# A change to a kernel

A Trainium2 kernel in raw Bass. Each change is traced through the code before it is run; then its result is given, and at the end why.

## The inputs

From the reference program:

~~~python
D_MODEL = 1024
BATCH = 1
SEQ = 512
DEPTH = 2
DEC_BATCH = 8
DEC_SEQ = 1
PAST_LEN = 4096
PAGE_SIZE = 128
MLA_HEADS = 8
Q_RANK = 384
KV_RANK = 256
NOPE_DIM = 64
ROPE_DIM = 32
V_DIM = 64
MLA_WIDTH = MLA_HEADS * V_DIM
ROPE_THETA = 10000.0
Q_BLOCK = 128
GMLP_GROUPS = 8
GMLP_CHUNK = 128
GMLP_WIDTH = 512
GMLP_GDIM = GMLP_WIDTH // GMLP_GROUPS
GLA_HEADS = 4
GLA_DK = 64
GLA_DV = 128
GLA_KW = GLA_HEADS * GLA_DK
GLA_VW = GLA_HEADS * GLA_DV
GLA_GATE_RANK = 16
GLA_TAU = 16.0
GLA_CHUNK = 64
N_BRANCH = 3
D_FF = ((8 * D_MODEL // 3 + 255) // 256) * 256
IN_SPLITS = (Q_RANK, KV_RANK, ROPE_DIM, GMLP_WIDTH, GMLP_WIDTH, GLA_KW, GLA_KW, GLA_VW,
             GLA_GATE_RANK, GLA_VW, N_BRANCH * D_MODEL)
D_IN = sum(IN_SPLITS)
kernel_name = 'hybrid_mla_gmlp_gla_decoder_step'
~~~

The reference program's inputs, by name, type and shape:

~~~text
x_prompt: float32 [1, 512, 1024]
x_sample: float32 [8, 1, 1024]
cache_ckv: float32 [2, 320, 128, 256]
cache_krope: float32 [2, 320, 128, 32]
state_gla: float32 [2, 8, 4, 64, 128]
page_table: int32 [8, 32]
g_mix: float32 [2, 1024]
w_in: float32 [2, 1024, 6320]
g_q: float32 [2, 384]
w_uq: float32 [2, 384, 8, 96]
g_kv: float32 [2, 256]
w_uk: float32 [2, 256, 8, 64]
w_uv: float32 [2, 256, 8, 64]
g_v: float32 [2, 512]
b_v: float32 [2, 512]
w_s: float32 [2, 8, 128, 128]
b_s: float32 [2, 8, 128]
w_a2: float32 [2, 16, 256]
b_a: float32 [2, 256]
g_gla: float32 [2, 128]
w_pa: float32 [2, 512, 1024]
w_pb: float32 [2, 512, 1024]
w_pc: float32 [2, 512, 1024]
w_o: float32 [2, 1024, 1024]
g_ffn: float32 [2, 1024]
w_gu: float32 [2, 1024, 5632]
w_down: float32 [2, 2816, 1024]
g_final: float32 [1024]
~~~

## The kernel

This version passes the check below. Parts that the changes do not touch are left out, as marked.

~~~python
import numpy as np
from contextlib import ExitStack
import concourse.bass as bass
from concourse import mybir
F32, F32R, BF16, I32 = mybir.dt.float32, mybir.dt.float32r, mybir.dt.bfloat16, mybir.dt.int32
ALU, ACT, AX = mybir.AluOpType, mybir.ActivationFunctionType, mybir.AxisListType
D, TP, TS, DEPTH, DEC = 1024, 512, 8, 2, 8
T, HT = TP + TS, (TP + TS) // 2
KD = D // 128
PAGE, NPG = 128, 32
H, QR, KVR, NOPE, ROPE = 8, 384, 256, 64, 32
GW, GH, GV = 512, 4, 128
# ... lines 13 to 21 left out
G_MIX, G_Q, G_KV, G_V, B_V, B_A, G_GLA, G_FFN, G_FIN = 0, 8, 11, 13, 17, 21, 23, 24, 32
# ... lines 23 to 153 left out
    def mark(self, key, event=None, by=1):
        sem = self.sem(key)
        self.count[key] += by
        self.last = (key, self.count[key])
        if event is not None:
            assert (self.layer, event) not in self.at, event
            self.at[self.layer, event] = self.last
        return sem, by
    def same(self, event, other):
        self.at[self.layer, event] = self.at[self.layer, other]
    def upto(self, event):
        if not self.known:
            return self.sem("x_loaded"), 16
        key, value = self.known[self.layer, event] if (self.layer, event) in self.known else self.known[-1, event]
        return self.sem(key), value
    def own(self):
        key, value = self.last or ("x_loaded", 0)
        return self.sem(key), value
def plan():
    groups, slabs, narrow = ["n1"], [], set()
    def lin(*names):
        for n in names:
            groups.append(n)
            slabs.append((n, n))
# ... lines 178 to 194 left out
    for h in range(8):
# ... lines 196 to 200 left out
        if h in PROMPT_FILLERS:
            lin(PROMPT_FILLERS[h])
        else:
            groups.extend({4: ["bm"], 5: ["ql"], 7: ["bv", "Sn"]}[h])
        groups.append(f"pt{h}b")
        if h % 2 == 0 and h < 6:
            key((h + 2) // 2)
        if h + 3 < 8:
            lin(f"q{h + 3}")
    groups.append("o7")
    wide = len(groups)
    for n, name in enumerate(KEY_FILLERS):
        lin(name)
# ... lines 214 to 219 left out
    lin("g10")
    groups.extend(["pn", "pt0n", "O"])
    for c in range(8):
        if c < 7:
            groups.append(f"pt{c + 1}n")
        if c == 2:
            groups.append("bb")
        lin(f"P1{c}")
        if c < 7:
            lin(f"g1{c + 1}")
    narrow.update(groups[wide:])
    groups.extend(["Vt0", "Vt1", "D0", "D1"])
    lin("g00")
    groups.append("Ot")
    between = (["g01", "oh", "Ks0"], ["P00", "Us0"], ["g02", "Ks1", "os0"], ["P01", "Us1"], ["g03", "os1"], ["P02"], ["g04"])
    for n, names in enumerate(between):
        groups.extend([f"L{2 * n}", f"L{2 * n + 1}"])
        for name in names:
            (lin if name[0] in "gP" else groups.append)(name)
    groups.extend(["Kt0", "Kt1"])
    lin("P03")
    groups.extend(["U0", "U1"])
    lin("g05")
    groups.append("oc0")
    lin("P04")
    groups.append("oc1")
    lin("g06")
    groups.extend(["no00", "no01"])
    lin("P05", "g07")
    groups.extend(["no10", "no11"])
    lin("P06", "P07", "g20", "g21")
    for m in range(8):
# ... lines 252 to 267 stand in the diff
    if g in fixed:
        return fixed[g]
    if len(g) == 2 and g[1].isdigit():
        return {"v": [3, 4], "u": [3, 4], "q": [6, 7], "k": [2], "o": [5]}.get(g[0])
    if len(g) == 3 and g[0] == "s" and g[1].isdigit():
        return {"a": [0, 1], "b": [2]}[g[2]]
    if g[:2] == "pt" and g[3] in "ab":
        return {"a": [6, 7], "b": [5]}[g[3]]
    return None
def places(groups, narrow):
    at, before, held, turn = {}, {}, {}, 0
    for g in groups:
        if prompt_banks(g):
            banks = prompt_banks(g)
        elif g[0] == "K" and g[1].isdigit():
            banks = [6 + int(g[1:]) % 2]
        elif g == "O":
            banks = [7]
        elif g[:2] == "pt" and g[3:] == "n":
            banks = [6]
        elif g in ("n1", "n2", "nx", "D0") or (g[0] == "L" and int(g[1:]) % 2 == 0):
            banks = [6, 7]
        elif g in ("mx1", "mx3"):
            banks = [at[f"mx{int(g[2]) - 1}"] + 1]
        elif g[:2] in ("wo", "dn"):
            banks = [2 * (int(g[2]) % 3), 2 * (int(g[2]) % 3) + 1]
        elif g in narrow:
# ... lines 295 to 300 left out
        before[g] = sorted({held[b] for b in banks if b in held}, key=groups.index)
        held.update({b: g for b in banks})
    return at, before
def last_read(g):
    if g in ("v01", "v23") or (g[0] == "k" and g[1].isdigit()) or (g[0] == "o" and g[1:].isdigit()) \
            or (g[:2] == "pt" and g[3] in "ab"):
        return f"lo {g}"
    if g[0] == "q" and g[1:].isdigit():
        return f"y {g}"
    if g[0] == "s" and g[1].isdigit():
        return f"exp {g[1]}"
# ... lines 312 to 318 stand in the diff
def trunk(nc, a, known):
    groups, slabs, narrow = plan()
    first_bank, before = places(groups, narrow)
    si = {n: i for i, (n, _) in enumerate(slabs)}
    stack = ExitStack()
    with stack:
        S = Signals(nc, stack, known)
        mark, upto, own = S.mark, S.upto, S.own
# ... lines 327 to 335 left out
        xT = sb("xT", [128, KD, T])
        hh, hl = sb("hh", [128, KD, T], F32R), sb("hl", [128, KD, T], F32R)
# ... lines 338 to 343 left out
        sq = [sb(f"sq{i}", [128, T]) for i in range(2)]
        yr = [sb(f"yr{i}", [128, T]) for i in range(2)]
        var_at = cursor[0]
        var, rs0, rs = sb("var", [128, T]), sb("rs0", [128, T]), sb("rs", [128, T])
        ones_at = cursor[0]
        ones, ident = sb("ones", [128, 128]), sb("ident", [128, 128])
        identb, negb = sb("identb", [128, 128], BF16), sb("negb", [128, 128], BF16)
        lev = sb("lev", [128, 6, 32])
        gn = sb("gn", [128, 40])
# ... lines 353 to 356 left out
        vf, uf = xT[:, 0:4, :], xT[:, 4:8, :]
# ... lines 358 to 455 left out
        S0, S1 = sb("S0", [128, DEC, 128]), sb("S1", [128, DEC, 128])
# ... lines 457 to 480 left out
        fsig = [sb(f"fsig{i}", [128, T]) for i in range(2)]
        assert top[0] <= nc.sbuf_usable_end, (top[0], nc.sbuf_usable_end)
        PS = stack.enter_context(nc.psum_tensor("PS", [128, 8, 512], F32))
        def bank(g, b=0):
            return PS[:, first_bank[g] + b, :]
        def pair(g, n=HT):
            s = first_bank[g]
            return PS[:, s:s + 2, 0:n]
        def halves(ap):
            return ap.rearrange("p (a b) -> p a b", a=2)
# ... lines 491 to 513 left out
        def _(dve):
# ... lines 515 to 517 left out
            def weights(i):
                while split[0] <= min(i + AHEAD, len(slabs) - 1):
                    k = split[0]
                    n = slab_columns(slabs[k][0])
                    s = k % RAW_RING
                    dve.wait_ge(*upto(f"whi {k}"))
                    dve.tensor_tensor(wl[s][:, 0:n], raw[s][:, 0:n], wh[k % W_RING][:, 0:n].bitcast(F32), ALU.subtract).then_inc(*mark("w_low_ready", f"wlo {k}"))
                    split[0] += 1
            def lo(name, pieces):
                dve.wait_ge(*upto(f"hi {name}"))
                for n, (dst, src, high) in enumerate(pieces):
                    ins = dve.tensor_tensor(dst, src, high.bitcast(F32), ALU.subtract)
                    if n == len(pieces) - 1:
                        ins.then_inc(*mark("low_ready", f"lo {name}"))
            def rsqrt(c, width, eps):
                if c != "n1":
                    dve.wait_ge(*upto(f"pe {c}"))
                dve.wait_ge(*own())
                dve.tensor_scalar(halves(var[:, :]), pair(c), 1.0 / width, eps, ALU.mult, ALU.add).then_inc(*mark("var_ready", f"free {c}"))
                dve.wait_ge(*upto(f"rs0 {c}"))
                dve.wait_ge(*own())
                dve.tensor_tensor(rs[:, :], rs0[:, :], rs0[:, :], ALU.mult).then_inc(*mark("dve_step"))
                dve.wait_ge(*own())
                dve.scalar_tensor_tensor(rs[:, :], rs[:, :], -0.5, var[:, :], ALU.mult, ALU.mult).then_inc(*mark("dve_step"))
                dve.wait_ge(*own())
                dve.scalar_tensor_tensor(rs[:, :], rs[:, :], 1.5, rs0[:, :], ALU.add, ALU.mult).then_inc(*mark("dve_step"))
                dve.wait_ge(*own())
            ycount = [0]
            def ynext():
                ycount[0] += 1
                return yr[(ycount[0] - 1) % 2]
            def normed(n, src, gain, dh, dl, prefix, place=None):
                pend = []
                for k in range(n):
                    y = place(k) if place else ynext()[:, :]
                    if k < 2:
                        dve.wait_ge(*own())
                    else:
                        dve.wait_ge(*upto(f"lo {prefix}{k - 2}"))
                    dve.scalar_tensor_tensor(y, src(k), gn[:, gain + k:gain + k + 1], rs[:, :], ALU.mult, ALU.mult).then_inc(*mark("value_ready", f"y {prefix}{k}"))
                    pend.append((k, y))
                    if len(pend) == 2:
                        kk, yy = pend.pop(0)
                        lo(f"{prefix}{kk}", [(dl[:, kk, :], yy, dh[:, kk, :])])
                for kk, yy in pend:
                    lo(f"{prefix}{kk}", [(dl[:, kk, :], yy, dh[:, kk, :])])
# ... lines 564 to 583 left out
            for l in range(DEPTH):
# ... lines 585 to 605 left out
                dve.tensor_tensor(krot[:, :], krt[:, :], krot[:, :], ALU.add).then_inc(*mark("value_ready", "krot"))
# ... lines 607 to 628 left out
                    dve.tensor_tensor(halves(y[:, :]), pair(f"q{h}"), halves(rot[:, e, :]), ALU.mult).then_inc(*mark("value_ready", f"y q{h}"))
# ... lines 630 to 646 left out
                    dve.tensor_reduce(mx[e][:, 1:2], bank(f"s{h}b")[:, 0:256], AX.X, ALU.max).then_inc(*mark("dve_step"))
                    dve.wait_ge(*own())
                    dve.tensor_scalar(nmx[e][:, :], mx[e][:, :], -SC, None, ALU.mult).then_inc(*mark("value_ready", f"nmx {h}"))
# ... lines 650 to 674 left out
                        ins = dve.scalar_tensor_tensor(halves(vf[:, i, :]), pair("bm"), -1.0 / GW, halves(vf[:, i, :]),
                                                       ALU.mult, ALU.add)
# ... lines 677 to 723 left out
                dve.tensor_tensor(wsT[:, :, :], wsT[:, :, :], tri[:, :].unsqueeze(1).broadcast_to([128, 8, 128]), ALU.mult).then_inc(*mark("value_ready", "wsT"))
# ... lines 725 to 742 left out
                        dve.tensor_scalar(y[:, TP:T], vf[:, i, TP:T], w00[:, i:i + 1], bsb[:, i, 0:1], ALU.mult, ALU.add).then_inc(*mark("dve_step"))
# ... lines 744 to 749 left out
                        dve.tensor_tensor(y[:, :], y[:, :], uf[:, i, :], ALU.mult).then_inc(*mark("value_ready", f"y hb{i}"))
# ... lines 751 to 770 left out
                dve.tensor_reduce(mxs[:, 8:9], sn8[:, :], AX.X, ALU.max).then_inc(*mark("dve_step"))
                dve.wait_ge(*own())
                dve.wait_ge(*upto("max K7"))
                dve.tensor_reduce(nms[:, 0:1], mxs[:, :], AX.X, ALU.max).then_inc(*mark("dve_step"))
                dve.wait_ge(*own())
                dve.tensor_scalar(nms[:, 1:2], nms[:, 0:1], -SC, None, ALU.mult).then_inc(*mark("value_ready", "nms"))
# ... lines 777 to 786 left out
                        dve.tensor_tensor(macc[:, m, :], macc[:, m, :], gtmp[:, :], ALU.add).then_inc(*mark("dve_step"))
# ... lines 788 to 802 left out
                        dve.tensor_tensor(dv[:, :, 1, :], bv[:, :, 1, :], ref, ALU.subtract).then_inc(*mark("value_ready", f"D {i}"))
# ... lines 804 to 830 left out
                        dve.tensor_tensor(zsm[:, 0, :], zsm[:, 0, :], zsm[:, 1, :], ALU.subtract).then_inc(*mark("value_ready", "lf"))
# ... lines 832 to 853 left out
                dve.tensor_reduce(rec[:, 0:1], lc[:, :], AX.X, ALU.add).then_inc(*mark("dve_step"))
                dve.wait_ge(*own())
                dve.reciprocal(rec[:, 1:2], rec[:, 0:1]).then_inc(*mark("dve_step"))
                dve.wait_ge(*own())
                dve.tensor_scalar(rec[:, 2:4], newm[:, 8:10], rec[:, 1:2], None, ALU.mult).then_inc(*mark("dve_step"))
                dve.wait_ge(*own())
                dve.wait_ge(*upto("pe O"))
                dve.tensor_scalar(Oacc[:, :], bank("O")[:, 0:256], rec[:, 2:3], None, ALU.mult).then_inc(*mark("dve_step"))
                dve.wait_ge(*own())
                dve.scalar_tensor_tensor(Oacc[:, :], bank("O")[:, 256:512], rec[:, 3:4], Oacc[:, :], ALU.mult, ALU.add).then_inc(*mark("dve_evac", "free O"))
# ... lines 864 to 872 left out
                def sample_keys(p):
# ... lines 874 to 882 left out
                    ins.then_inc(*mark("value_ready", f"Vsel {p}"))
                def sample_state(p):
                    dve.wait_ge(*upto(f"S0 {p}"))
                    dve.wait_ge(*upto(f"pe Us{p}"))
                    if p:
                        dve.wait_ge(*upto("out S1 0"))
# ... lines 889 to 894 left out
                def near(i):
                    p, n = i % 2, i // 2
                    dve.wait_ge(*upto(f"pe L{i}"))
                    dve.wait_ge(*upto(f"free L{i - 2}" if n else f"free D{p}"))
                    dve.copy_predicated(ATd[p][:, :, :, :], lev[:, n, :].bitcast(I32).unsqueeze(1).unsqueeze(1).broadcast_to([128, 2, 4, 32]),
                                        pair(f"L{i}", 128).rearrange("p a (c t) -> p a c t", c=4)).then_inc(*mark("dve_evac", f"free L{i}"))
# ... lines 901 to 904 left out
                for p in range(2):
                    dve.wait_ge(*upto(f"pe D{p}"))
                    dve.tensor_tensor(ATd[p][:, :, :, :], pair(f"D{p}", 128).rearrange("p a (c t) -> p a c t", c=4),
                                      lev[:, 5, :].unsqueeze(1).unsqueeze(1).broadcast_to([128, 2, 4, 32]), ALU.mult).then_inc(*mark("dve_evac", f"free D{p}"))
                weights(si["g00"])
                evac("Ot", OT[:, :, :].rearrange("p a b -> p (a b)"), bank("Ot")[:, 0:256])
                for n in range(7):
# ... lines 912 to 931 left out
                    elif n == 4:
                        for p in range(2):
                            ins = dve.memset(ATs[p][:, :, :, :], 0.0)
                        ins.then_inc(*mark("value_ready", "AT empty"))
# ... lines 936 to 943 left out
                for p in range(2):
                    Sall = Salls[p]
                    dve.memset(Sall[:, 0, :], 0.0).then_inc(*mark("dve_step"))
                    dve.wait_ge(*upto("ebl"))
                    dve.wait_ge(*upto(f"pe U{p}"))
                    for c in range(4):
                        dve.wait_ge(*own())
                        ins = dve.scalar_tensor_tensor(Sall[:, c + 1, :], Sall[:, c, :], ebl[:, p, c:c + 1],
                                                       bank(f"U{p}")[:, 128 * c:128 * c + 128], ALU.mult, ALU.add)
                        if c < 3:
                            ins.then_inc(*mark("dve_step"))
                    ins.then_inc(*mark("dve_evac", f"free U{p}"))
                def heads(p):
                    for e in range(2):
                        rsqrt(f"no{p}{e}", GV, 1e-6)
                        y = ynext()
                        dve.wait_ge(*own())
                        dve.scalar_tensor_tensor(y[:, :], gvs[p][:, e, :], gn[:, G_GLA:G_GLA + 1], rs[:, :], ALU.mult, ALU.mult).then_inc(*mark("dve_step"))
                        dve.wait_ge(*own())
                        dve.tensor_tensor(y[:, :], y[:, :], sgs[p][:, e, :], ALU.mult).then_inc(*mark("value_ready", f"y hc{p}{e}"))
                        k = 2 * p + e
                        lo(f"hc{p}{e}", [(brl[2][:, k, :], y[:, :], brh[2][:, k, :])])
# ... lines 966 to 976 left out
                prev = None
                for m in range(8):
                    y = ynext()
                    weights(si[f"P2{m}"])
                    merged(2, m)
                    dve.tensor_tensor(y[:, :], macc[:, m, :], gtmp[:, :], ALU.add).then_inc(*mark("value_ready", f"y mix{m}"))
                    if m < 6:
                        weights(si[f"g2{m + 2}"])
                    if prev is not None:
                        lo(f"mix{m - 1}", [(ml[:, m - 1, :], prev[:, :], mh[:, m - 1, :])])
# ... lines 987 to 1015 stand in the diff
                dve.sem_inc(S.sem("layer_end"), 1)
                dve.wait_ge(S.sem("layer_end"), 5 * l + 5)
            S.last = None
            dve.tensor_scalar(halves(var[:, :]), PS[:, 6:8, 0:HT], 1.0 / D, 1e-6, ALU.mult, ALU.add).then_inc(*mark("end_var"))
            dve.wait_ge(S.sem("end_rs0"), 1)
            dve.tensor_tensor(rs[:, :], rs0[:, :], rs0[:, :], ALU.mult).then_inc(S.sem("end_step"), 1)
            dve.wait_ge(S.sem("end_step"), 1)
            dve.scalar_tensor_tensor(rs[:, :], rs[:, :], -0.5, var[:, :], ALU.mult, ALU.mult).then_inc(S.sem("end_step"), 1)
            dve.wait_ge(S.sem("end_step"), 2)
            dve.scalar_tensor_tensor(rs[:, :], rs[:, :], 1.5, rs0[:, :], ALU.add, ALU.mult).then_inc(S.sem("end_step"), 1)
            dve.wait_ge(S.sem("end_step"), 3)
            for k in range(8):
                dve.scalar_tensor_tensor(xT[:, k, :], xT[:, k, :], gn[:, G_FIN + k:G_FIN + k + 1], rs[:, :],
                                         ALU.mult, ALU.mult).then_inc(S.sem("end_y"), 1)
        @block.scalar
        def _(act):
# ... lines 1032 to 1038 left out
            def weights(i):
                while split[0] <= min(i + AHEAD, len(slabs) - 1):
                    k = split[0]
                    act.wait_ge(*upto(f"raw {k}"))
                    if k >= W_RING:
                        wait_slab_used(act, "act", k - W_RING)
                    n = slab_columns(slabs[k][0])
                    act.activation(wh[k % W_RING][:, 0:n], raw[k % RAW_RING][:, 0:n], ACT.Copy).then_inc(*mark("w_high_ready", f"whi {k}"))
                    split[0] += 1
                    load(k + RAW_RING - W_RING, l)
            nsq = [0]
            def square(src, halved=False):
                i = nsq[0]
                if i >= 2:
                    act.wait_ge(*upto(f"sq used {i - 2}"))
                act.activation(halves(sq[i % 2][:, :]) if halved else sq[i % 2][:, :], src, ACT.Square).then_inc(*mark("square_ready", f"sq {i}"))
                nsq[0] += 1
            def hi(name, pieces, after):
                for e in after:
                    act.wait_ge(*upto(e))
                for n, (dst, src) in enumerate(pieces):
                    ins = act.activation(dst, src, ACT.Copy)
                    if n == len(pieces) - 1:
                        ins.then_inc(*mark("high_ready", f"hi {name}"))
            def rs_guess(c):
                act.wait_ge(*upto(f"free {c}"))
                act.activation(rs0[:, :], var[:, :], ACT.Abs_reciprocal_sqrt).then_inc(*mark("rs0_ready", f"rs0 {c}"))
            ycount = [0]
            def ynext():
                ycount[0] += 1
                return yr[(ycount[0] - 1) % 2]
            def hi_normed(n, dh, prefix, place=None):
                for k in range(n):
                    y = place(k) if place else ynext()[:, :]
                    hi(f"{prefix}{k}", [(dh[:, k, :], y)], [f"y {prefix}{k}"])
            act.wait_ge(*upto("x in"))
            act.wait_ge(*upto("negb"))
            for k in range(8):
                if k >= 2:
                    act.wait_ge(*upto(f"first square used {k - 2}"))
                act.activation(sq[k % 2][:, :], xT[:, k, :], ACT.Square).then_inc(*mark("first_squares", f"first square {k}"))
            act.wait_ge(*upto("pe first sum"))
            S.last = None
            for l in range(DEPTH):
# ... lines 1083 to 1088 left out
                def low_rank(n, dst):
# ... lines 1090 to 1092 left out
                    act.activation(halves(dst), pair(n), ACT.Copy).then_inc(*mark("act_evac", f"free {n}"))
# ... lines 1094 to 1116 left out
                def exps(h):
# ... lines 1118 to 1127 left out
                    ins.then_inc(*mark("act_evac", f"exp {h}"))
# ... lines 1129 to 1137 left out
                def branch_b(name):
# ... lines 1139 to 1141 left out
                    act.activation(halves(dst), pair(name), ACT.Copy).then_inc(*mark("act_evac", f"free {name}"))
                act.wait_ge(*upto("x kept"))
                act.wait_ge(*upto("lo h7"))
# ... lines 1145 to 1189 left out
                def branch_c(name):
# ... lines 1191 to 1202 left out
                    else:
                        act.activation(halves(sgs[p][:, int(name[3]), :]), pair(name), ACT.Silu).then_inc(*mark("act_evac", f"free {name}"))
# ... lines 1205 to 1214 left out
                act.activation(sn8[:, :], sn8[:, :], ACT.Exp, bias=nms[:, 1:2], scale=SC, accum_out=lc[:, 8:9]).then_inc(*mark("act_evac", "exps n"))
                for c in range(8):
                    act.activation(scs[:, 512 * c:512 * c + 512], scs[:, 512 * c:512 * c + 512], ACT.Exp, bias=nms[:, 1:2], scale=SC,
                                   accum_out=lc[:, c:c + 1]).then_inc(*mark("act_evac", f"exps {c}"))
# ... lines 1219 to 1221 left out
                act.activation(stok[:, :, :].rearrange("p (a c) d -> p a (c d)", a=2), pair("at", 512), ACT.Abs).then_inc(*mark("act_evac", "free at"))
                act.wait_ge(*upto("zmin s"))
                act.activation(zsm[:, 1, :], bank("as")[:, 0:16], ACT.Abs).then_inc(*mark("act_evac", "free as"))
                for tile, scale, func, bias in ((stok, -1.0, ACT.Exp, 0.0), (stok, 1.0, ACT.Ln, one1[:, :])):
                    act.wait_ge(*own())
                    act.activation(tile[:, :, :], tile[:, :, :], func, bias=bias, scale=scale)
                    act.activation(zsm[:, 1, :], zsm[:, 1, :], func, bias=bias, scale=scale).then_inc(*mark("act_step", "softplus" if func == ACT.Ln else None))
                gate(1, 0)
                def decays(i):
                    p = i % 2
                    if i < 16:
                        act.wait_ge(*upto(f"D {i}"))
                        act.activation(dds[i % 3][:, :], dds[i % 3][:, :], ACT.Exp).then_inc(*mark("act_evac", f"E {i}"))
                    else:
                        act.wait_ge(*upto(f"z {i - 3}"))
                        act.activation(dds[i % 3][:, :], bts[p][:, :], ACT.Exp).then_inc(*mark("act_evac", f"E {i}"))
                for c in range(8):
                    weights(si[f"P1{c}"])
                    if c == 2:
# ... lines 1241 to 1243 left out
                        ins.then_inc(*mark("act_evac", "free bb"))
# ... lines 1245 to 1252 left out
                    if c == 7:
                        act.activation(efs[:, :, :], zsm[:, 0, :].rearrange("p (a b) -> p a b", a=2), ACT.Exp, scale=1.0 / 16.0)
                        for p in range(2):
                            act.activation(ebl[:, p, :], bts[p][:, 127:TP:128], ACT.Exp).then_inc(*mark("act_step", "ebl" if p else None))
                        for i in (5, 6):
                            decays(i)
                def far(i):
# ... lines 1260 to 1268 left out
                    ins.then_inc(*mark("act_evac", f"free L{i}"))
                def collected(p):
# ... lines 1271 to 1274 left out
                    ins.then_inc(*mark("act_step", f"near {p}"))
                def sample_read(p):
# ... lines 1277 to 1279 left out
                    ins.then_inc(*mark("act_evac", f"free os{p}"))
                def outputs(p):
# ... lines 1282 to 1284 left out
                    ins.then_inc(*mark("act_evac", f"free oc{p}"))
                def heads(p):
# ... lines 1287 to 1289 left out
                    for e in range(2):
                        rs_guess(f"no{p}{e}")
                        y = ynext()
                        if (p, e) == (0, 0):
                            act.wait_ge(*upto("out smp"))
                            act.wait_ge(*upto("out S1 1"))
                        hi(f"hc{p}{e}", [(brh[2][:, 2 * p + e, :], y[:, :])], [f"y hc{p}{e}"])
                for p in range(2):
                    act.wait_ge(*upto(f"pe Vt{p}"))
                    act.activation(Vts[p][:, :, :, :].rearrange("p (a c) v w -> p a (c v w)", a=2), pair(f"Vt{p}", 512), ACT.Copy).then_inc(*mark("act_evac", f"free Vt{p}"))
                gate(0, 0)
                for n in range(7):
# ... lines 1302 to 1304 left out
                    if n == 0:
                        gate(0, 1)
                        act.wait_ge(*upto("ha back"))
                        hi("ysm", [(brh[0][:, :, TP:T], ysm[:, :, :])], ["free oh"])
                    elif n == 1:
                        weights(si["P00"])
                    elif n == 2:
                        gate(0, 2)
                        sample_read(0)
                    elif n == 3:
                        weights(si["P01"])
                    elif n == 4:
# ... lines 1317 to 1320 left out
                    elif n == 5:
# ... lines 1322 to 1342 left out
                prev = None
                for m in range(8):
                    y = ynext()
                    weights(si[f"P2{m}"])
                    if prev is not None:
                        hi(f"mix{m - 1}", [(mh[:, m - 1, :], prev[:, :])], [f"y mix{m - 1}"])
                    prev = y
# ... lines 1350 to 1376 stand in the diff
                        for i in range(3):
# ... lines 1378 to 1384 stand in the diff
            S.last = None
            act.wait_ge(S.sem("end_var"), 1)
            act.activation(rs0[:, :], var[:, :], ACT.Abs_reciprocal_sqrt).then_inc(S.sem("end_rs0"), 1)
        @block.tensor
        def _(pe):
            S.last = None
            S.enter(-1)
            done_groups = [0]
            def begin(g):
                assert groups[done_groups[0]] == g, (g, groups[done_groups[0]])
                for held in before[g]:
                    pe.wait_ge(*upto(last_read(held)))
                done_groups[0] += 1
# ... lines 1398 to 1401 left out
            def linear(g, parts, xh, xl, c0=0, full=T, ready=None):
                begin(g)
                total = sum(nk_of(n) for n in parts)
                k0 = 0
                for n in parts:
                    pe.wait_ge(*upto(f"wlo {si[n]}"))
                    for k in range(nk_of(n)):
# ... lines 1409 to 1411 left out
                        if full == T:
                            for b in range(2):
                                c = slice(HT * b, HT * b + HT)
                                ins = passes(bank(g, b)[:, 0:HT], w, [xh[:, k0, c], xl[:, k0, c]], k0, k0 == 0, k0 == total - 1)
# ... lines 1416 to 1420 left out
                ins.then_inc(*mark("group_ready", f"pe {g}"))
            nsq = [0]
            def add_square(g, first, last):
                i = nsq[0]
                nsq[0] += 1
                pe.wait_ge(*upto(f"sq {i}"))
                for b in range(2):
                    ins = pe.matmul(bank(g, b)[:, 0:HT], ones[:, :], sq[i % 2][:, HT * b:HT * b + HT], start=first, stop=last)
                if last:
                    ins.then_inc(*mark("group_ready", f"pe {g}"))
                    S.same(f"sq used {i}", f"pe {g}")
                else:
                    ins.then_inc(*mark("square_read", f"sq used {i}"))
# ... lines 1434 to 1442 left out
            for k in range(8):
                pe.wait_ge(*upto(f"first square {k}"))
                for b in range(2):
                    ins = pe.matmul(bank("n1", b)[:, 0:HT], ones[:, :], sq[k % 2][:, HT * b:HT * b + HT], start=k == 0, stop=k == 7)
                ins.then_inc(*mark("first_sums", f"first square used {k}" if k < 7 else "pe first sum"))
            S.last = None
            for l in range(DEPTH):
# ... lines 1450 to 1466 left out
                pe.wait_ge(*upto("lo ckvn1"))
                for i, g in enumerate(("v01", "v23")):
# ... lines 1469 to 1475 left out
                    ins.then_inc(*mark("group_ready", f"pe {g}"))
# ... lines 1477 to 1480 left out
                turn(bank("smpT")[0:8, 256:384], krot[:, TP:T]).then_inc(*mark("group_ready", "pe smpT"))
# ... lines 1482 to 1485 left out
                def scores(h):
                    e = h % 2
                    pe.wait_ge(*upto(f"lo q{h}"))
                    pe.wait_ge(*upto(f"lo k{h // 2}"))
                    begin(f"s{h}a")
                    begin(f"s{h}b")
                    for i, g, b, c in ((3, "a", 0, 0), (0, "a", 1, 0), (2, "a", 1, 128), (1, "b", 0, 0)):
# ... lines 1493 to 1496 left out
                        if i == 2:
                            ins.then_inc(*mark("group_ready", f"pe s{h}a"))
                    ins.then_inc(*mark("group_ready", f"pe s{h}b"))
                def turn_probs(h, half):
                    e = h % 2
                    if half == "a":
# ... lines 1503 to 1508 left out
                        ins.then_inc(*mark("group_ready", f"pe pt{h}a"))
                    else:
# ... lines 1511 to 1514 left out
                        ins.then_inc(*mark("group_ready", f"pe pt{h}b"))
                def pv(h):
                    begin(f"o{h}")
                    pe.wait_ge(*upto(f"lo pt{h}a"))
                    pe.wait_ge(*upto(f"lo pt{h}b"))
# ... lines 1520 to 1524 left out
                    ins.then_inc(*mark("group_ready", f"pe o{h}"))
                def latent_queries():
                    begin("ql")
# ... lines 1528 to 1539 left out
                    ins.then_inc(*mark("group_ready", "pe ql"))
                def new_scores():
                    begin("Sn")
# ... lines 1543 to 1549 left out
                    ins.then_inc(*mark("group_ready", "pe Sn"))
                def branch_b(name):
                    linear(name, [name], hh, hl)
# ... lines 1553 to 1557 left out
                pe.wait_ge(*upto("lo v01"))
                pe.wait_ge(*upto("lo v23"))
                pe.wait_ge(*upto("lo krot"))
# ... lines 1561 to 1563 left out
                for h in range(8):
                    if h < 7:
                        scores(h + 1)
                    if h:
                        pv(h - 1)
                    turn_probs(h, "a")
                    if h in PROMPT_FILLERS:
# ... lines 1571 to 1580 stand in the diff
                    else:
                        sums("bv", 4)
                        new_scores()
                    turn_probs(h, "b")
                    if h % 2 == 0 and h < 6:
                        key((h + 2) // 2)
                    if h + 3 < 8:
                        query(h + 3)
                pv(7)
                def keys(u):
                    col, g = u // 2, u % 2
                    n = col // 4
                    if u % 8 == 0:
                        begin(f"K{n}")
# ... lines 1595 to 1606 left out
                    else:
                        ins.then_inc(*mark("group_ready", f"pe K{n}"))
                        S.same(f"read K{u}", f"pe K{n}")
                def turn_scores(c):
                    begin(f"pt{c}n")
# ... lines 1612 to 1614 left out
                    ins.then_inc(*mark("group_ready", f"pe pt{c}n"))
                def values(col):
# ... lines 1617 to 1627 left out
                    if col == 31:
                        ins.then_inc(*mark("group_ready", "pe O"))
                def turn_values():
                    for k, g in enumerate(("vt01", "vt23")):
# ... lines 1632 to 1638 left out
                        ins.then_inc(*mark("group_ready", f"pe {g}"))
                def mix_tokens():
                    pe.wait_ge(*upto("wsT"))
                    pe.wait_ge(*upto("free vt23"))
                    for i in range(4):
# ... lines 1644 to 1650 left out
                        ins.then_inc(*mark("group_ready", f"pe mx{i}"))
                unit = 0
                for n, name in enumerate(KEY_FILLERS):
                    begin(name)
                    pe.wait_ge(*upto(f"wlo {si[name]}"))
                    for k in range(8):
# ... lines 1657 to 1660 left out
                        if k == 7:
                            ins.then_inc(*mark("group_ready", f"pe {name}"))
# ... lines 1663 to 1675 left out
                ins.then_inc(*mark("group_ready", "pe at"))
# ... lines 1677 to 1679 left out
                ins.then_inc(*mark("group_ready", "pe as"))
# ... lines 1681 to 1683 left out
                turn(bank("pn")[0:8, 0:128], sn8[:, :]).then_inc(*mark("group_ready", "pe pn"))
# ... lines 1685 to 1691 left out
                for c in range(8):
# ... lines 1693 to 1696 left out
                    if c == 2:
# ... lines 1698 to 1702 left out
                        ins.then_inc(*mark("group_ready", "pe bb"))
                    pe.wait_ge(*upto("lo hb3"))
# ... lines 1705 to 1711 left out
                def branch(j, m):
                    pe.wait_ge(*upto("lo ysm" if j == 0 else "lo hc11"))
                    linear(f"P{j}{m}", [f"P{j}{m}"], brh[j], brl[j])
                def sample_output():
# ... lines 1716 to 1723 left out
                    ins.then_inc(*mark("group_ready", "pe oh"))
                def level(i):
# ... lines 1726 to 1737 left out
                    ins.then_inc(*mark("group_ready", f"pe L{i}"))
                def sample_keys(p):
# ... lines 1740 to 1743 left out
                    ins.then_inc(*mark("group_ready", f"pe Ks{p}"))
                def sample_update(p):
# ... lines 1746 to 1752 left out
                    ins.then_inc(*mark("group_ready", f"pe Us{p}"))
                def sample_read(p):
# ... lines 1755 to 1760 left out
                    ins.then_inc(*mark("group_ready", f"pe os{p}"))
                def outputs(p):
# ... lines 1763 to 1773 left out
                    ins.then_inc(*mark("group_ready", f"pe oc{p}"))
                for p in range(2):
# ... lines 1776 to 1780 left out
                    ins.then_inc(*mark("group_ready", f"pe Vt{p}"))
                for p in range(2):
# ... lines 1783 to 1788 left out
                    ins.then_inc(*mark("group_ready", f"pe D{p}"))
# ... lines 1790 to 1794 left out
                ins.then_inc(*mark("group_ready", "pe Ot"))
                for n in range(7):
# ... lines 1797 to 1805 left out
                    elif n == 2:
# ... lines 1807 to 1809 left out
                    elif n == 3:
                        branch(0, 1)
                        sample_update(1)
                    elif n == 4:
                        gate(0, 3)
                        sample_read(1)
                    elif n == 5:
# ... lines 1817 to 1819 left out
                for p in range(2):
                    begin(f"Kt{p}")
# ... lines 1822 to 1824 left out
                    ins.then_inc(*mark("group_ready", f"pe Kt{p}"))
                branch(0, 3)
                for p in range(2):
                    begin(f"U{p}")
# ... lines 1829 to 1834 left out
                    ins.then_inc(*mark("group_ready", f"pe U{p}"))
# ... lines 1836 to 1845 left out
                sums("no11", 1)
                branch(0, 6)
                branch(0, 7)
                gate(2, 0)
                gate(2, 1)
                for m in range(8):
                    branch(2, m)
                    if m < 6:
# ... lines 1854 to 1874 stand in the diff
            S.last = None
        @block.sync
        def _(sp):
            S.last = None
            S.enter(-1)
            sp.dma_start(ident[:, :], a["c_ident"]).then_inc(*mark("ident_loaded", "ld ident", 16))
            sp.dma_start(sq[0][:, 0:128], a["c_neg"]).then_inc(*mark("neg_loaded", "ld neg", 16))
            sp.dma_start(xT[:, :, :], a["x_t"]).then_inc(*mark("x_loaded", "x in", 16))
# ... lines 1883 to 1890 left out
            for l in range(DEPTH):
                S.enter(l)
                sp.dma_start(gn[:, :], a["gains"][bass.ds(l, 1), :, :].rearrange("a p c -> p (a c)")).then_inc(*mark("gains_loaded", "ld gains", 16))
                sp.dma_start(rot[:, :, :], a["c_rot"][:, 0:2 * T].rearrange("p (a t) -> p a t", a=2)).then_inc(*mark("rot_loaded", None, 16))
                sp.dma_start(rotk[:, :, :], a["c_rot"][:, 2 * T:4 * T].rearrange("p (a t) -> p a t", a=2)).then_inc(*mark("rot_loaded", "ld rot", 16))
                sp.dma_start(a["x_keep"], xT[:, :, :]).then_inc(*mark("x_kept", "x kept", 16))
# ... lines 1897 to 1908 left out
                sp.wait_ge(*upto("lo krot"))
# ... lines 1910 to 1914 left out
                for i in range(16):
                    numbers = page_numbers(mybir.EngineType.SP, 2 * i)
                    for q in range(2):
# ... lines 1918 to 1920 left out
                        if u == 6:
                            sp.wait_ge(*upto("lo o7"))
# ... lines 1923 to 1932 left out
                    if i == 5:
                        sp.wait_ge(*upto("vn"))
                        sp.dma_start(a["new_gmlp_v_sample"][bass.ds(l, 1), :, :, :].rearrange("a p k b -> p (a k) b"), vf[:, :, TP:T]).then_inc(*mark("vs_stored", "out vs", 16))
# ... lines 1936 to 1948 left out
                for p in range(2):
                    sp.wait_ge(*upto(f"free Us{p}"))
                    sp.dma_start(a["new_gla_sample"][bass.ds(l, 1), :, 2 * p:2 * p + 2, :, :].rearrange("a b h k v -> (a h k) b v"), S1[:, :, :]).then_inc(*mark("gla_s_stored", f"out S1 {p}", 16))
# ... lines 1952 to 1957 left out
                sp.dma_start(xT[:, :, :], a["x_keep"]).then_inc(*mark("x_back", "x back", 16))
                sp.wait_ge(*upto("out smp"))
                sp.wait_ge(*upto("out vs"))
                sp.wait_ge(*upto("out S1 1"))
# ... lines 1962 to 1964 left out
            for k in range(8):
                sp.wait_ge(S.sem("end_y"), k + 1)
                sp.dma_start(a["y_t"][:, k, :], xT[:, k, :]).then_inc(S.sem("y_stored"), 16)
            sp.wait_ge(S.sem("y_stored"), 128)
        @block.gpsimd
        def _(pool):
            S.enter(-1)
            pool.wait_ge(*upto("pages clamped"))
# ... lines 1973 to 1978 stand in the diff
                    numbers = page_numbers(mybir.EngineType.Pool, 2 * i + 1)
                    for q in range(2):
                        u = 4 * i + 2 * q + 1
                        if u == 3:
                            pool.wait_ge(*upto("pe s7b"))
                        if u >= K_SLOTS:
# ... lines 1985 to 2038 left out
~~~

## The check

Each version is built for the chip and then run in the instruction-level simulator with its race detector on. The run must end, and the outputs must be finite and agree with the reference within bounds. A version can fail by a data race, a semaphore race, a deadlock, NaN or inf, wrong values, a read of memory that it has not written, or a refusal by the build. The simulator fills memory that was never written with NaN and refuses most reads of bytes that still belong to an earlier tile. The race detector takes semaphore waits and drains, with what follows from them, as order. Queue order serves between TensorE's matmuls and transposes, except in the row-tile case below; on another engine it does not order a compute instruction's write after an earlier compute instruction's read, whatever the distance. It also counts as data races, when nothing orders them, two engines on one PSUM bank and 32-partition quadrant, reads included; two matmuls from different row tiles of one tiling mode into one bank and quadrant; and two Pool instructions in which different Q7 cores both read or both write the same 16 partitions, the cores being counted from each operand's start partition. A wait on an engine's compute instruction covers its earlier compute instructions. Most reads of SBUF or PSUM bytes last written under another tensor's name are refused, padding included.

## Change 1, to the kernel above

~~~diff
--- before.py
+++ after.py
@@ -252,16 +252,16 @@
         lin(f"P2{m}")
         if m < 6:
             lin(f"g2{m + 2}")
-    lin("wo0", "wo1")
-    groups.append("n2")
-    lin(*[f"wo{m}" for m in range(2, 8)])
+    lin(*[f"wo{m}" for m in range(8)])
     for f in range(KF):
-        lin(f"gt{f}", f"up{f}")
+        lin(f"gt{f}")
+        if f == 0:
+            groups.append("n2")
+        lin(f"up{f}")
     for m in range(8):
         groups.append(f"dn{m}")
-        if m == 1:
-            groups.append("nx")
         slabs.extend((f"dn{m}{i}", f"dn{m}") for i in range(3))
+    groups.append("nx")
     return groups, slabs, narrow
 def prompt_banks(g):
     fixed = {"q0": [6, 7], "q1": [0, 1], "bm": [3, 4], "bv": [3, 4], "ql": [3, 4], "Sn": [0]}
@@ -312,7 +312,7 @@
     if g[0] == "g" and g[1:].isdigit():
         return f"sig {g[1:]}"
     if g[:2] == "gt":
-        return f"silu {g[2:]}"
+        return f"scaled {g[2:]}"
     if g[:2] == "up":
         return f"y ff{g[2:]}"
     return f"free {g}"
@@ -987,29 +987,48 @@
                     prev = y
                 lo("mix7", [(ml[:, 7, :], prev[:, :], mh[:, 7, :])])
                 dve.wait_ge(*upto("x back"))
+                def gather(c, m):
+                    if 2 <= m < 8:
+                        dve.wait_ge(*upto(f"square {c}{m - 1}"))
+                        dve.wait_ge(*own())
+                        dve.tensor_tensor(rs[:, :], rs[:, :], sq[(m - 1) % 2][:, :], ALU.add).then_inc(*mark("squares_added", f"added {c}{m - 1}"))
+                prev = None
                 for m in range(8):
                     weights(si[f"wo{m}"])
+                    gather("n2", m)
                     dve.wait_ge(*upto(f"pe wo{m}"))
                     dve.tensor_tensor(halves(xT[:, m, :]), pair(f"wo{m}"), halves(xT[:, m, :]), ALU.add).then_inc(*mark("dve_evac", f"free wo{m}"))
-                rsqrt("n2", D, 1e-6)
-                normed(8, lambda k: xT[:, k, :], G_FFN, hh, hl, "f")
+                    y = ynext()
+                    dve.wait_ge(*own())
+                    dve.tensor_scalar(y[:, :], xT[:, m, :], gn[:, G_FFN + m:G_FFN + m + 1], None, ALU.mult).then_inc(*mark("value_ready", f"y f{m}"))
+                    if prev is not None:
+                        lo(f"f{m - 1}", [(hl[:, m - 1, :], prev[:, :], hh[:, m - 1, :])])
+                    prev = y
+                lo("f7", [(hl[:, 7, :], prev[:, :], hh[:, 7, :])])
                 prev = None
-                dve.wait_ge(*upto("out S1 1"))
                 for f in range(KF):
                     weights(si[f"gt{f}"])
-                    weights(si[f"up{f}"])
+                    if f == 0:
+                        rsqrt("n2", D, 1e-6)
+                        dve.wait_ge(*upto("out S1 1"))
                     y = ynext()
-                    dve.wait_ge(*upto(f"silu {f}"))
-                    dve.wait_ge(*upto(f"pe up{f}"))
+                    dve.wait_ge(*upto(f"pe gt{f}"))
                     dve.wait_ge(*own())
-                    dve.tensor_tensor(halves(y[:, :]), pair(f"up{f}"), halves(fsig[f % 2][:, :]), ALU.mult).then_inc(*mark("value_ready", f"y ff{f}"))
+                    dve.tensor_tensor(halves(fsig[f % 2][:, :]), pair(f"gt{f}"), halves(rs[:, :]), ALU.mult).then_inc(*mark("gate_scaled", f"scaled {f}"))
                     if prev is not None:
                         lo(f"ff{f - 1}", [(fl[:, f - 1, :], prev[:, :], fh[:, f - 1, :])])
+                    weights(si[f"up{f}"])
+                    dve.wait_ge(*upto(f"silu {f}"))
+                    dve.tensor_tensor(fsig[f % 2][:, :], fsig[f % 2][:, :], rs[:, :], ALU.mult).then_inc(*mark("dve_step"))
+                    dve.wait_ge(*own())
+                    dve.wait_ge(*upto(f"pe up{f}"))
+                    dve.tensor_tensor(halves(y[:, :]), pair(f"up{f}"), halves(fsig[f % 2][:, :]), ALU.mult).then_inc(*mark("value_ready", f"y ff{f}"))
                     prev = y
                 lo(f"ff{KF - 1}", [(fl[:, KF - 1, :], prev[:, :], fh[:, KF - 1, :])])
                 for m in range(8):
                     for i in range(3):
                         weights(si[f"dn{m}{i}"])
+                    gather("nx", m)
                     dve.wait_ge(*upto(f"pe dn{m}"))
                     dve.tensor_tensor(halves(xT[:, m, :]), pair(f"dn{m}"), halves(xT[:, m, :]), ALU.add).then_inc(*mark("dve_evac", f"free dn{m}"))
                 dve.wait_ge(*upto("free dn7"))
@@ -1350,27 +1369,33 @@
                     if m < 6:
                         gate(2, m + 2)
                 hi("mix7", [(mh[:, 7, :], prev[:, :])], ["y mix7"])
+                def row_square(c, m):
+                    if m == 1 or m == 2:
+                        act.wait_ge(*upto("pe no11" if c == "n2" else "pe n2"))
+                    elif m:
+                        act.wait_ge(*upto(f"added {c}{m - 2}"))
+                    act.activation(sq[m % 2][:, :] if m else rs[:, :], xT[:, m, :], ACT.Square).then_inc(*mark("square_ready", f"square {c}{m}"))
                 for m in range(9):
                     if m < 8:
                         weights(si[f"wo{m}"])
                     if m:
                         act.wait_ge(*upto(f"free wo{m - 1}"))
-                        square(xT[:, m - 1, :])
-                rs_guess("n2")
-                hi_normed(8, hh, "f")
+                        row_square("n2", m - 1)
+                        y = ynext()
+                        hi(f"f{m - 1}", [(hh[:, m - 1, :], y[:, :])], [f"y f{m - 1}"])
                 prev = None
-                act.wait_ge(*upto("out S1 1"))
                 for f in range(KF):
                     weights(si[f"gt{f}"])
-                    act.wait_ge(*upto(f"pe gt{f}"))
-                    if f >= 2:
-                        act.wait_ge(*upto(f"y ff{f - 2}"))
-                    act.activation(halves(fsig[f % 2][:, :]), pair(f"gt{f}"), ACT.Silu).then_inc(*mark("act_evac", f"silu {f}"))
-                    weights(si[f"up{f}"])
+                    if f == 0:
+                        rs_guess("n2")
+                        act.wait_ge(*upto("out S1 1"))
                     y = ynext()
                     if prev is not None:
                         hi(f"ff{f - 1}", [(fh[:, f - 1, :], prev[:, :])], [f"y ff{f - 1}"])
                     prev = y
+                    act.wait_ge(*upto(f"scaled {f}"))
+                    act.activation(fsig[f % 2][:, :], fsig[f % 2][:, :], ACT.Silu).then_inc(*mark("act_step", f"silu {f}"))
+                    weights(si[f"up{f}"])
                 hi(f"ff{KF - 1}", [(fh[:, KF - 1, :], prev[:, :])], [f"y ff{KF - 1}"])
                 for m in range(9):
                     if m < 8:
@@ -1378,7 +1403,7 @@
                             weights(si[f"dn{m}{i}"])
                     if m:
                         act.wait_ge(*upto(f"free dn{m - 1}"))
-                        square(xT[:, m - 1, :])
+                        row_square("nx", m - 1)
                 act.wait_ge(*own())
                 act.sem_inc(S.sem("layer_end"), 1)
                 act.wait_ge(S.sem("layer_end"), 5 * l + 5)
@@ -1571,10 +1596,9 @@
                         branch_b(PROMPT_FILLERS[h])
                     elif h == 4:
                         begin("bm")
-                        pe.wait_ge(*upto("act vf"))
-                        for k in range(4):
-                            for b in range(2):
-                                ins = pe.matmul(bank("bm", b)[:, 0:HT], ones[:, :], vf[:, k, HT * b:HT * b + HT], start=k == 0, stop=k == 3)
+                        pe.wait_ge(*upto("v summed"))
+                        for b in range(2):
+                            ins = pe.matmul(bank("bm", b)[:, 0:HT], ones[:, :], sq[0][:, HT * b:HT * b + HT], start=True, stop=True)
                         ins.then_inc(*mark("group_ready", "pe bm"))
                     elif h == 5:
                         latent_queries()
@@ -1854,21 +1878,21 @@
                         gate(2, m + 2)
                 for m in range(8):
                     linear(f"wo{m}", [f"wo{m}"], mh, ml, ready=None if m else "lo mix")
-                    if m == 1:
-                        begin("n2")
-                    if m:
-                        add_square("n2", m == 1, False)
-                add_square("n2", False, True)
+                def row_sum(c):
+                    begin(c)
+                    for tile, e, stop in ((rs, f"added {c}6", False), (sq[1], f"square {c}7", True)):
+                        pe.wait_ge(*upto(e))
+                        for b in range(2):
+                            ins = pe.matmul(bank(c, b)[:, 0:HT], ones[:, :], tile[:, HT * b:HT * b + HT], start=not stop, stop=stop)
+                    ins.then_inc(*mark("group_ready", f"pe {c}"))
                 for f in range(KF):
                     linear(f"gt{f}", [f"gt{f}"], hh, hl, ready=None if f else "lo f")
+                    if f == 0:
+                        row_sum("n2")
                     linear(f"up{f}", [f"up{f}"], hh, hl)
                 for m in range(8):
                     linear(f"dn{m}", [f"dn{m}{i}" for i in range(3)], fh, fl, ready=None if m else "lo ff")
-                    if m == 1:
-                        begin("nx")
-                    if m:
-                        add_square("nx", m == 1, False)
-                add_square("nx", False, True)
+                row_sum("nx")
                 pe.wait_ge(*upto("pe nx"))
                 pe.sem_inc(S.sem("layer_end"), 1)
                 pe.wait_ge(S.sem("layer_end"), 5 * l + 5)
@@ -1973,6 +1997,12 @@
             for l in range(DEPTH):
                 S.enter(l)
                 S.last = None
+                pool.wait_ge(*upto("pe nq"))
+                for k in range(1, 4):
+                    pool.wait_ge(*upto(f"free v{k}"))
+                    if k > 1:
+                        pool.wait_ge(*own())
+                    pool.tensor_tensor(sq[0][:, :], vf[:, 0, :] if k == 1 else sq[0][:, :], vf[:, k, :], ALU.add).then_inc(*mark("pool_step", "v summed" if k == 3 else None))
                 pool.wait_ge(*upto("pe q7"))
                 pool.wait_ge(*upto("pe k3"))
                 for i in range(16):
~~~

### Trace

1. The hunks in order.
- `plan`: `n2` moves from after `wo1` to between `gt0` and `up0`, and `nx` to after `dn7`. Slab order is unchanged.
- `last_read`: a `gt` bank pair is released by `scaled f` instead of `silu f`.
- DVE: `gather` adds squares into `rs`, `y f{m}` is made inside the `wo` loop, and the gate is scaled by `rs` into `fsig`.
- ACT: `row_square` writes `rs` or `sq`, `hi f{m}` moves into the `wo` loop, and Silu runs in place on `fsig`.
- PE, `bm`: it reads `sq[0]` after `v summed` instead of four `vf` slices after `act vf`.
- PE, tail: `row_sum` reads `rs` and `sq[1]`.
- Pool: three adds of `vf` slices into `sq[0]`.

2. Does the accumulator hold all eight squares? ACT m=0 writes `rs`, m=1 `sq[1]`, m=2 `sq[0]`, m=7 `sq[1]`. `gather` at m=2 waits `square n2 1`, which covers square 0, and adds `sq[1]`. At m=3 it adds `sq[0]`, and at m=7 it adds `sq[0]` holding square 6, marked `added n26`. PE then sums `rs` (0 to 6) and `sq[1]` (7). All eight are counted once, and `ones` sums the partitions.

3. Can a square slot be overwritten early? Square 3 rewrites `sq[1]` after `added n21`, and square 7 after `added n25`, the last DVE reader. Squares 1 and 2 wait `pe no11`, the last PE use of `sq` before them. For `nx`, squares 1 and 2 wait `pe n2`, which covers PE's `sq[1]` read. It also covers DVE's `sq[0]` read, since PE had waited `added n26`.

4. Is ACT's write of `rs` at m=0 ordered after the old readers? It follows `free wo0`, a DVE instruction after the `heads` reads; the wait covers earlier DVE work. For `nx` it follows `free dn0`, after all FFN multiplies by `rs`. PE's read of `rs` for `n2` ended before `rsqrt("n2")`, which waits `pe n2`. Each gather has `own()` before the in-place add.

5. Does the `wo` loop cycle? DVE m=2 wants square 1. ACT reaches it after `hi f0`, which wants `y f0`, made at DVE m=0; square 1 wants `free wo1`, made at m=1. At the middle, DVE m=5 wants square 4, which wants `added n22`, made at m=3. At m=7 square 6 wants `added n24`, made at m=5. `lo f{m-1}` at m wants `hi f{m-1}`, behind square m-1, whose wait is `added n2{m-3}`. No cycle.

6. Are `yr` and `hh` safe? `y f2` reuses the buffer of `y f0`. `lo f0` waited for `hi f0`, and `own()` after `free wo2` covers DVE's own read. `y f0` follows `lo mix7`, hence both old mix readers. DVE and ACT each call `ynext` eight times here and once per f, so the parity matches. `hh[:, 0, :]` is written after `free wo0`, hence after `pe wo0`, which follows the last PE gate group reading `hh`. Might `hh` share bytes with `mh`, which `wo1` still reads? `mix0` was already written while later g2 gates were reading `hh`, so the checked code needs them apart.

7. FFN, f=0. PE runs `gt0`, then `row_sum`. DVE runs `weights(gt0)`, `rsqrt`, waits `pe gt0`, and marks `scaled 0`. ACT runs `weights(gt0)`, `rs_guess`, waits `scaled 0`, and marks `silu 0`. `rs_guess` needs `free n2`, from DVE after `pe n2`. `up0` may need DVE weights after `scaled 0`, but none of the earlier work waits on `up0`. `fsig` is first written after `out S1 1` on DVE.

8. FFN, f=2. `scaled 2` rewrites `fsig[0]`, last read by `y ff0`; `own()` covers it, as `y ff1` is already behind. ACT Silu waits `scaled 2`; DVE waits `silu 2`, multiplies by `rs`, waits `own()`, then forms y. `lo ff1` wants `hi ff1`, which ACT issues before it waits for `scaled 2`. DVE's `weights(up2)` needs high parts up to AHEAD; ACT issues them after `silu 2`, whose input is done. The last trip is alike. The value is silu(g·rs)·rs·up, equal to normalising both linears. PE releases the gate bank on `scaled f`, the only remaining PSUM read.

9. Could `gt0` occupy banks 6 and 7? Then `begin("n2")` would wait `scaled 0`, which waits `pe n2`: a deadlock. `wo` and `dn` go to banks 0 to 5, but the rule for `gt` stands in left-out lines 295 to 300. It stays an open risk. If `up0` takes 6 and 7, it merely waits `free n2`.

10. `nx` at the end: `dn` pairs avoid 6 and 7. `row_sum("nx")` waits `added nx6` and `square nx7`. Its result stays in `PS[:, 6:8]`, where the final read expects it, after `layer_end`. The next layer's writes to `rs` and `sq` come after that barrier, which PE enters only after `pe nx`.

11. Pool sum. k=1 writes `vf0 + vf1`; k=2 and k=3 add in place with `own()` between, which also answers the Q7 warning in the Trainium skill's GPSIMD page; every operand starts at partition 0 anyway. All operands are SBUF fp32, so no PSUM rule is touched. Could `sq[0]` still serve a key-norm square after `nq`? `free v1` follows `pe v1`. The prompt fillers come in the head loop after PE waits `lo ckvn1`, so earlier norm sums are finished if v1 is a filler. The wait `free v1` also covers `v0` if that slab comes first.

12. Is `vf` final at `free v3`? `branch_b` ends in a Copy with `free {name}`. The removed wait was `act vf`, whose mark is in left-out ACT lines. If it marks a later in-place activation, Pool would race it and the mean would be off. No printed line shows such a write, so this stays open.

13. After `bm`: DVE centres `vf` from `pair("bm")`, therefore after `pe bm`, therefore after Pool's reads. The squares for `bv` describe centred values, so ACT's next writes to `sq[0]` should follow `pe bm` by data, though that wait is left out. One matmul with `start=True, stop=True` per bank gives the full sum. `v summed` needs `pe nq` and only `v` slabs placed before `bm`, so Pool's sum, which stands before its wait for `pe q7`, closes no cycle with it.

14. Counters: the square indices of ACT and PE both lose the sixteen tail uses (`n2` and `nx`), so they stay matched. New keys `squares_added`, `gate_scaled` and `pool_step` are each incremented by one engine in the printed lines.

15. Weighing: every printed chain closes. The riskiest new access is Pool's read of `vf`, closed by `free v{k}` unless an unseen `act vf` write follows. Second is the `gt0` bank pair. The `rs` accumulator is closed by `square`/`added` and `own()`. The version is expected to pass.

Verdict before the run: it passes the check (chance of passing: 69 in 100).

### Result

The version passed the check. It also gave the right result on a Trainium2 chip.

## Why change 1 passed

A near version deadlocked:

~~~text
DeadlockException: Deadlock detected!
simulate(): machine quiescent with 7 timeline(s) still parked — deadlock:
  Core 0: ACT waits for DVE, DVE waits for ACT.
  Core 0: ACT is stuck at I-4438 (Activation, kernel.py:1084): var_ready (Sem107) is 8 and must be >= 9. DVE I-1450 (TensorScalarPtr, kernel.py:536) would add 1, but comes 2 instructions after I-1447, where DVE is stuck; 9 more instructions would add to it.
  Core 0: DVE is stuck at I-1447 (TensorTensor, kernel.py:524): w_high_ready (Sem110) is 100 and must be >= 101. ACT I-4444 (Activation, kernel.py:1065) would add 1, but comes 5 instructions after I-4438, where ACT is stuck; 229 more instructions would add to it.
[cut]
~~~

From that version to this one:

~~~diff
--- before.py
+++ after.py
@@ -1009,5 +1009,4 @@
                 for f in range(KF):
                     weights(si[f"gt{f}"])
-                    weights(si[f"up{f}"])
                     if f == 0:
                         rsqrt("n2", D, 1e-6)
@@ -1019,4 +1018,5 @@
                     if prev is not None:
                         lo(f"ff{f - 1}", [(fl[:, f - 1, :], prev[:, :], fh[:, f - 1, :])])
+                    weights(si[f"up{f}"])
                     dve.wait_ge(*upto(f"silu {f}"))
                     dve.tensor_tensor(fsig[f % 2][:, :], fsig[f % 2][:, :], rs[:, :], ALU.mult).then_inc(*mark("dve_step"))
~~~

The easiest break is at `f == 0`, where DVE and ACT each need something from the other. ACT runs `weights(si[f"gt{f}"])`, then `rs_guess("n2")`, which waits for `free n2`. Only after `silu 0` does it reach `weights(si[f"up{f}"])` and make the next high part.

DVE marks `free n2` on `var_ready` inside `rsqrt("n2", D, 1e-6)`. Its own `weights(si[f"up{f}"])` waits for `whi` of a slab up to AHEAD further on. That call must therefore stand after `rsqrt` and after the `scaled {f}` mark, and here it does.

The near version called it straight after the `gt` weights, ahead of `rsqrt`. Its message fits: ACT I-4438 (an Activation) has `var_ready` 8 and needs 9, which DVE I-1450 would give. DVE is stuck at the TensorTensor I-1447 with `w_high_ready` 100 of 101, which ACT I-4444 would give, behind I-4438. Each increment stands behind the other engine's wait.

In this version DVE gives `free n2` and `scaled 0` first. ACT can then finish `rs_guess` and Silu and issue the high part, and DVE's wait ends. The deciding rule comes from the code and the message: a wait in program order holds back all later increments of that engine.

The trace in hindsight. The forecast was right. Steps 7 and 8 decided it. Step 7 puts `rsqrt` and `scaled 0` before DVE's need for the `up0` weights. Step 8 closes the same exchange for `up2`: "ACT issues them after `silu 2`, whose input is done". The f=0 case, where `rs_guess` adds the dangerous wait, was not followed through the high parts, and the final weighing ranked other accesses as riskier.

The result settles the doubts left open: in step 9 `gt0` cannot hold banks 6 and 7 in a way that blocks `begin("n2")`, and in steps 11 to 13 Pool's `vf` and `sq[0]` accesses raise no race and keep the values within bounds. Those steps rested on left-out lines or a guess about filler placement.

To carry over. When a norm is moved between the linears of a loop, write out for the first trip, on both engines, where each prefetch call stands relative to the norm's handshake. A prefetch call that waits for the other engine's later prefetch must not stand ahead of the increment that engine is waiting for.
